# A change to a kernel

A Trainium2 kernel in raw Bass. Each change is traced through the code before it is run; then its result is given, and at the end why.

## The inputs

From the reference program:

~~~python
D_MODEL = 1024
BATCH = 1
SEQ = 256
DEPTH = 2
MIX_WIDTH = D_MODEL
GMLP_WIDTH = MIX_WIDTH // 2
N_GMLP_HEADS = 8
GMLP_HEAD_DIM = GMLP_WIDTH // N_GMLP_HEADS
CHUNK = 128
DIFF_WIDTH = MIX_WIDTH - GMLP_WIDTH
N_DIFF_HEADS = 4
DIFF_V_DIM = DIFF_WIDTH // N_DIFF_HEADS
DIFF_HEAD_DIM = DIFF_V_DIM // 2
BLOCK_Q = 128
IN_WIDTH = 2 * GMLP_WIDTH + 3 * DIFF_WIDTH
D_FF = ((8 * D_MODEL // 3 + 127) // 128) * 128
N_EXPERTS = 8
TOP_K = 2
D_FF_EXPERT = D_FF
N_DENSE = (DEPTH + 1) // 2
N_MOE = DEPTH // 2
N_MOD = 6
EPS = 1e-6
kernel_name = "hybrid_gmlp_diffattn_moe_adaln"
_drawn_inputs = setup_inputs
def setup_inputs(seed: int = 0) -> dict:
    key = jax.random.key(seed)
    ks = jax.random.split(key, 32)
    f32 = jnp.float32
    nrm = lambda k, shape, s: jax.random.normal(k, shape, f32) * s
    D = D_MODEL
    return {
        "x": nrm(ks[0], (BATCH, SEQ, D), 1.0),
        "c": nrm(ks[1], (BATCH, D), 1.0),
        "w_ada": nrm(ks[2], (DEPTH, D, N_MOD * D), 0.5 * D ** -0.5),
        "b_ada": nrm(ks[3], (DEPTH, N_MOD * D), 0.02),
        "norm1_g": 1.0 + nrm(ks[4], (DEPTH, D), 0.02),
        "norm2_g": 1.0 + nrm(ks[5], (DEPTH, D), 0.02),
        "w_in": nrm(ks[6], (DEPTH, D, IN_WIDTH), D ** -0.5),
        "w_out": nrm(ks[7], (DEPTH, MIX_WIDTH, D), MIX_WIDTH ** -0.5),
        "gmlp_vnorm_g": 1.0 + nrm(ks[8], (DEPTH, GMLP_WIDTH), 0.02),
        "gmlp_ws": nrm(ks[9], (DEPTH, N_GMLP_HEADS, CHUNK, CHUNK), CHUNK ** -0.5),
        "gmlp_bs": 1.0 + nrm(ks[10], (DEPTH, N_GMLP_HEADS, CHUNK), 0.1),
        "lam_q1": nrm(ks[11], (DEPTH, DIFF_HEAD_DIM), 0.1),
        "lam_k1": nrm(ks[12], (DEPTH, DIFF_HEAD_DIM), 0.1),
        "lam_q2": nrm(ks[13], (DEPTH, DIFF_HEAD_DIM), 0.1),
        "lam_k2": nrm(ks[14], (DEPTH, DIFF_HEAD_DIM), 0.1),
        "diff_subln_g": 1.0 + nrm(ks[15], (DEPTH, DIFF_V_DIM), 0.02),
        "ffn_w_gate": nrm(ks[16], (N_DENSE, D, D_FF), D ** -0.5),
        "ffn_w_up": nrm(ks[17], (N_DENSE, D, D_FF), D ** -0.5),
        "ffn_w_down": nrm(ks[18], (N_DENSE, D_FF, D), D_FF ** -0.5),
        "w_router": nrm(ks[19], (N_MOE, D, N_EXPERTS), D ** -0.5),
        "moe_w_gate": nrm(ks[20], (N_MOE, N_EXPERTS, D, D_FF_EXPERT), D ** -0.5),
        "moe_w_up": nrm(ks[21], (N_MOE, N_EXPERTS, D, D_FF_EXPERT), D ** -0.5),
        "moe_w_down": nrm(ks[22], (N_MOE, N_EXPERTS, D_FF_EXPERT, D), D_FF_EXPERT ** -0.5),
        "final_g": 1.0 + nrm(ks[23], (D,), 0.02),
    }
def setup_inputs(seed=0):
    import zlib
    import numpy as np
    out = dict(_drawn_inputs(seed))
    spreads = {}
    factors = {'norm1_g': 7.039,
     'norm2_g': 3.762,
     'gmlp_vnorm_g': 8.0,
     'lam_q1': 4.446,
     'lam_k1': 4.929,
     'lam_q2': 6.103,
     'lam_k2': 5.383,
     'diff_subln_g': 25.076,
     'final_g': 8.525}
    for name, (base, spread) in spreads.items():
        noise = np.random.default_rng([zlib.crc32(name.encode()), seed]).standard_normal(out[name].shape)
        drawn = base * np.exp(spread * noise) if base else spread * noise
        out[name] = __import__('jax').numpy.asarray(drawn.astype(out[name].dtype))
    for name, factor in factors.items():
        out[name] = (out[name] * factor).astype(out[name].dtype)
    return out
~~~

## The kernel

This version passes the check below. Parts that the changes do not touch are left out, as marked.

~~~python
import math
from contextlib import ExitStack
import numpy as np
import concourse.bass as bass
from concourse import mybir
from concourse.alu_op_type import AluOpType as ALU
ACT = mybir.ActivationFunctionType
AX = mybir.AxisListType
F32 = mybir.dt.float32
F32R = mybir.dt.float32r
I32 = mybir.dt.int32
U32 = mybir.dt.uint32
P = 128
# ... lines 14 to 16 left out
NT = SEQ // P
DEPTH = 2
GW = 512
NG = 8
GD = GW // NG
NH = 4
DV = 128
DH = 64
INW = 2 * GW + 3 * NH * DV
# ... lines 26 to 29 left out
CB = 512
# ... lines 31 to 55 left out
IN_ORDER = [2, 3, 4, 1, 0]
Q_AT, K_AT, V_AT, G_AT, U_AT = range(5)
# ... lines 58 to 66 left out
    for layer in range(DEPTH):
# ... lines 68 to 103 left out
def trunk(nc, t, out):
# ... lines 105 to 127 left out
    with ctx:
# ... lines 129 to 177 left out
        subln = sb("subln", [P, DV])
# ... lines 179 to 188 left out
        qT = sb("qT", [P, NH, SEQ], offset=at_mod + SH1 * D * 4)
        kT = sb("kT", [P, NH, SEQ], offset=at_mod + SC1 * D * 4)
# ... lines 191 to 194 left out
        def prob(h, m, cols):
            c0 = 3 * CB if h % 2 == 0 else 0
            return z[:, m, c0 + cols.start:c0 + cols.stop]
# ... lines 198 to 208 left out
        fT_hi_end = sb("fT_hi_end", [P, NT, FB], F32R, offset=zbase + D * 4)
        fT_lo_end = sb("fT_lo_end", [P, NT, FB], F32R, offset=zbase + D * 4 + NT * FB * 4)
        more_hi = sb("more_hi", [P, NB, SUB], F32R, offset=at_mod)
        more_lo = sb("more_lo", [P, 2, SUB], F32R, offset=at_mod + NB * SUB * 4)
        more_lo2 = sb("more_lo2", [P, SUB], F32R, offset=at_ada + 2 * NT * P * 4)
        assert (NB + 2) * SUB <= G2 * D and 2 * NT * P + SUB <= 5 * CB
        o = base
        hg = sb("hg", [P, D], offset=o); o += D * 4
        y_sb = sb("y_sb", [P, D], offset=o); o += D * 4
        put = sb("put", [P, NT * P], offset=o); o += NT * P * 4
        gate_of = sb("gate_of", [P, NT, ROUNDS_MAX * NE], offset=o); o += NT * ROUNDS_MAX * NE * 4
        logitT = sb("logitT", [NE, SEQ], offset=o); o += SEQ * 4
        tok_int = sb("tok_int", [P, 3, NT], I32, offset=o); o += 32
        tok_row = sb("tok_row", [P, 3, NT], offset=o); o += 32
        rows_of = sb("rows_of", [P, NT, ROUNDS_MAX * NE + 1, 2], F32R, offset=o); o += NT * (ROUNDS_MAX * NE + 1) * 8
        o = (o + 31) // 32 * 32
        idx = sb("idx", [P, 3], U32, offset=o); o += 32
        mT_hi_end = sb("mT_hi_end", [P, 2 * SLOTS], F32R, offset=o); o += 2 * SLOTS * 4
        mT_lo_end = sb("mT_lo_end", [P, 2 * SLOTS], F32R, offset=o); o += 2 * SLOTS * 4
        assert o <= base + 2 * KT * SEQ * 4
        o = base + 2 * KT * SEQ * 4
        m_htok = sb("m_htok", [P, NT, D], offset=o)
        rows_hi = sb("rows_hi", [P, NT, D], F32R, offset=at_w)
        rows_lo = sb("rows_lo", [P, NT, D], F32R, offset=at_w + NB * SUB * 4)
        y_pairs = [sb(f"y_pairs{a}", [P, 2, D], offset=o + a * NT * D * 4) for a in range(NT)]
        o += NT * D * 4
        r_hT = sb("r_hT", [P, KT, SEQ], offset=o)
        o += NT * D * 4
        hgT_hi = sb("hgT_hi", [P, KT, SLOTS], F32R, offset=o); o += KT * SLOTS * 4
        hgT_lo = sb("hgT_lo", [P, KT, SLOTS], F32R, offset=o); o += KT * SLOTS * 4
        slot_int = sb("slot_int", [P, P], I32, offset=o)
        raw_before = sb("raw_before", [P, P], offset=o + P * 4)
        before = sb("before", [P, P], offset=o + FB * 4)
        m_silu = sb("m_silu", [P, MB], offset=o); o += MB * 4
        m_act = sb("m_act", [P, MB], offset=o); o += MB * 4
        at_mT = at_ada + 2 * NT * P * 4 + SUB * 4
        mT_hi = sb("mT_hi", [P, MB // P * SLOTS], F32R, offset=at_mT)
        mT_lo = sb("mT_lo", [P, MB // P * SLOTS], F32R, offset=at_mT + MB // P * SLOTS * 4)
        assert at_mT + 2 * (MB // P) * SLOTS * 4 <= at_rows
        pick = sb("pick", [P, NT, SLOTS], F32R, offset=at_ada)
        pick_last = sb("pick_last", [P, NT, SLOTS], offset=at_ada + NT * SLOTS * 4)
        slot_of = sb("slot_of", [P, NT, ROUNDS_MAX * NE + 1], offset=o); o += 224
        logit = sb("logit", [P, NT, NE], offset=o); o += 64
        top = sb("top", [P, NT, 8], offset=o); o += 64
        top_i = sb("top_i", [P, NT, 8], U32, offset=o); o += 64
        top_f = sb("top_f", [P, NT, 8], offset=o); o += 64
        gap = sb("gap", [P, NT, 1], offset=o); o += 32
        e2 = sb("e2", [P, NT, 1], offset=o); o += 32
        w12 = sb("w12", [P, NT, 2], offset=o); o += 32
        wsum = sb("wsum", [P, NT, 1], offset=o); o += 32
        hit = sb("hit", [P, NT, 2, NE], offset=o); o += NT * 2 * NE * 4
        mask = sb("mask", [P, NT, NE], offset=o); o += 64
        most = sb("most", [P, ROUNDS_MAX], offset=o); o += 32
        rounds_f = sb("rounds_f", [P, ROUNDS_MAX], offset=o); o += 32
        rounds = sb("rounds", [P, 2], I32, offset=o); o += 32
        slot_no = sb("slot_no", [P, P], offset=at_rows)
        assert o <= nc.sbuf_usable_end, o
        def hi_of(s):
            if s < S_MOE:
                return w_hi[:, s % NB, :]
            b = (s - S_MOE) % NB_MOE
            return more_hi[:, b, :] if b < NB else w_hi[:, (s - NB_MOE) % NB, :]
        def lo_of(s):
            if s < S_MOE:
                return w_lo[:, s % NB, :]
            b = (s - S_MOE) % NB_MOE
            if b < NB:
                return more_lo[:, b, :] if b < 2 else more_lo2[:, :]
            return w_lo[:, (s - NB_MOE) % NB, :]
        h_rows = nc.dram_tensor("h_rows", (SEQ, D), F32, kind="Internal").ap()
        y_rows = nc.dram_tensor("y_rows", (2 * SEQ + SLOTS, D), F32, kind="Internal").ap()
        bank = [ctx.enter_context(nc.psum_tensor(f"bank{i}", [P, 512], F32)) for i in range(8)]
        def wait_quarter(engine, sems, stage, n):
            engine.wait_ge(sems[n % 2], 2 * stage + n // 2 + 1)
        def is_scale(i):
            return ADA[i][1] // 2 in (SC1, SC2)
        def mod_block(i):
            piece, half = divmod(ADA[i][1], 2)
            return mod[:, piece, CB * half:CB * half + CB]
        def in_bank(t, a):
# ... lines 289 to 294 stand in the diff
            return bank[(1, 3, 0, 2)[2 * j + a]]
        def tr_bank(i, half, a):
            if i in (1, 4):
                return bank[4 + a]
            if i == 2:
                return bank[(6, 1, 3, 0)[2 * a + half]]
            if i == 3:
                return bank[4 + 2 * a + half]
            return bank[2 + a] if half == 0 else bank[4 + a]
        def wait_rows(engine, sems, stage, a, half):
            engine.wait_ge(sems[a], 2 * stage + half + 1)
        def sum_bank(i):
            layer, j = ADA[i]
            if i < 4:
                return bank[7 - i % 2]
            if layer == 0 and (layer, j) in BESIDE_IN[layer][:3]:
                return bank[(2 * BESIDE_IN[layer].index((layer, j)) + 1) % 3]
            if (layer, j) == SUM_AFTER_FFN[1]:
                return bank[6]
            return bank[7]
        def sem(name):
            return ctx.enter_context(nc.semaphore(name))
        chunk_in = [sem(f"chunk_in{i}") for i in range(RING)]
        hi_done = sem("hi_done")
        split_done = sem("split_done")
        split_used = sem("split_used")
        sp_turn = sem("sp_turn")
        first_in = sem("first_in")
        x_in = sem("x_in")
        gain0_in = sem("gain0_in")
        gain_in = sem("gain_in")
        gain_used = sem("gain_used")
        rows_in = sem("rows_in")
        bias_in = sem("bias_in")
        bias_used = sem("bias_used")
        start_read = sem("start_read")
        silu_b_done = sem("silu_b_done")
        raw_ident_done = sem("raw_ident_done")
        ident_done = sem("ident_done")
        consts = sem("consts")
        pool_step = sem("pool_step")
        mixer_in = sem("mixer_in")
        vgain_in = sem("vgain_in")
        lam_in = sem("lam_in")
        route_in = sem("route_in")
        c_mm = sem("c_mm")
        silu_c_done = sem("silu_c_done")
        ada_mm = sem("ada_mm")
        sum_hi_done = sem("sum_hi_done")
        sum_lo_done = sem("sum_lo_done")
        ada_out = sem("ada_out")
        std_done = sem("std_done")
        h_scaled = sem("h_scaled")
        h_done = sem("h_done")
        h_own = sem("h_own")
        tr_mm = sem("tr_mm")
        tr_hi = sem("tr_hi")
        tr_lo = sem("tr_lo")
        in0_used = sem("in0_used")
        q_out = sem("q_out")
        k_out = sem("k_out")
        v_out = sem("v_out")
        g_out = sem("g_out")
        g_gelu = sem("g_gelu")
        u_out = sem("u_out")
        ws_mm = sem("ws_mm")
        ws_out = sem("ws_out")
        qk_mm = sem("qk_mm")
        qk_out_a = sem("qk_out_a")
        qk_out_v = sem("qk_out_v")
        vstat_done = sem("vstat_done")
        vstd_done = sem("vstd_done")
        vrstd_done = sem("vrstd_done")
        v_done = sem("v_done")
        vm_mm = sem("vm_mm")
        ua_done = sem("ua_done")
        v_step = sem("v_step")
        v_step2 = sem("v_step2")
        sc_mm = sem("sc_mm")
        negmax = sem("negmax")
        exp_done = sem("exp_done")
# ... lines 376 to 378 left out
        o_mm = sem("o_mm")
        o_out = sem("o_out")
# ... lines 381 to 574 left out
        def _(pool):
# ... lines 576 to 607 left out
            def v_squares(layer):
                for a in range(NT):
                    pool.wait_ge(g_gelu, NT * layer + a + 1)
                    pool.wait_ge(sc_mm, NH * (layer + 1))
# ... lines 612 to 614 left out
                pool.wait_ge(a_done, NH * (layer + 1))
# ... lines 616 to 682 left out
        def _(act):
# ... lines 684 to 688 left out
            def split_hi(s, src, like, base=0):
# ... lines 690 to 692 left out
                act.activation(like(hi_of(s)), src, ACT.Copy).then_inc(hi_done, 1)
# ... lines 694 to 724 left out
            def router_rows(a, half):
                act.wait_ge(r_mm, 2 * a + half + 1)
                act.activation(r_hT[:, 4 * half:4 * half + 4, P * a:P * a + P],
                               bank[2 * a + half][:, :].rearrange("p (k n) -> p k n", k=4), ACT.Copy).then_inc(r_out, 1)
            def tile_hi(i, a, half):
                act.wait_ge(tr_mm, 4 * i + 2 * a + half + 1)
                act.activation(hT_hi[:, 4 * half:4 * half + 4, P * a:P * a + P],
                               tr_bank(i, half, a)[:, :].rearrange("p (k n) -> p k n", k=4), ACT.Copy).then_inc(tr_hi, 1)
            def mixed_hi(i):
                for a in range(NT):
                    act.wait_ge(tr_mm, 4 * i + 2 + a + 1)
                    act.activation(hT_hi[:, 0:4, P * a:P * a + P],
                                   tr_bank(i, 1, a)[:, :].rearrange("p (k n) -> p k n", k=4),
                                   ACT.Copy).then_inc(tr_hi, 1)
            def pair_hi(i, pair):
                act.wait_ge(tr_mm, 4 * i + pair + 1)
                k0 = 4 + 2 * pair
                act.activation(hT_hi[:, k0:k0 + 2, :], bank[4 + pair][:, :].rearrange("p (k n) -> p k n", k=2),
                               ACT.Copy).then_inc(tr_hi, 1)
            ada_no = [4]
            ada_seen = [4]
            def modulation_out(before_block=None):
                upto_block = ada_no[0] if before_block is None else before_block
                for i in range(ada_seen[0], upto_block):
                    if not is_scale(i):
                        act.wait_ge(ada_mm, i + 1)
                        act.activation(mod_block(i), sum_bank(i)[:, :], ACT.Copy).then_inc(ada_out, 1)
                ada_seen[0] = max(ada_seen[0], upto_block)
            def bias(i):
# ... lines 754 to 757 left out
                act.activation(ada_bias[:, i % 2, :], b_rows[:, :], ACT.Copy, scale=ident[:, row:row + 1])\
                   .then_inc(bias_in, 1)
            def modulation_next():
                i = ada_no[0]
                ada_no[0] += 1
                modulation_out(i)
                if i + 2 < len(ADA):
                    bias(i + 2)
            def beside(i, piece):
                if i == 0 and piece == 2:
                    transposed(0, 1)
            def transposed(i, half):
                act.wait_ge(tr_mm, 4 * i + 2 * half + 1)
                act.activation(hT[:, 4 * half:4 * half + 4, 0:P],
                               tr_bank(i, half, 0)[:, :].rearrange("p (k n) -> p k n", k=4), ACT.Copy).then_inc(tr_hi, 2)
                if half == 0:
                    act.wait_ge(tr_mm, 4 * i + 2)
                    act.activation(hT[:, 0:4, P:2 * P],
                                   tr_bank(i, 0, 1)[:, :].rearrange("p (k n) -> p k n", k=4), ACT.Copy).then_inc(tr_lo, 2)
            act.wait_ge(pool_step, 3)
            then(act.activation(scratch[:, :], eps_col[:, :], ACT.Silu))
            act.wait_ge(c_mm, 1)
            act.activation(silu_c[:, :], bank[6][:, 0:KT], ACT.Silu).then_inc(silu_c_done, 1)
            def in_hi(layer, piece):
                j, half, q = IN_ORDER[piece // 4], piece // 2 % 2, piece % 2
                n = WHERE[("in", layer, j, half)]
                wait_chunk("in", n)
                split_hi(S_IN[layer] + piece, raw[:, n % RING, q * SUB:(q + 1) * SUB], flat)
            def gu_hi(b, q):
                n = WHERE[("gate", 0, b, 0)]
                wait_chunk("gate", n)
                wait_chunk("up", n + 1)
                split_hi(S_FFN + split_in_block(b, q), gu_raw(n, q), pairs)
            act.wait_ge(silu_c_done, 1)
            act.activation(silu_b[:, :, :, :], silu_c[:, :].rearrange("p (h k) -> p h k", h=2)[:, :, 0:2]
                           .unsqueeze(3).to_broadcast([P, 2, 2, P]), ACT.Copy).then_inc(silu_b_done, 1)
            act.wait_ge(ident_done, 1)
            act.wait_ge(rows_in, 16)
            bias(0)
            bias(1)
            for layer in range(DEPTH):
                if layer:
                    in_hi(layer, 0)
                    row_square(2, 0, 0)
                    row_square(2, 0, 1)
                    in_hi(layer, 1)
                    modulation_out(ada_no[0] - 1)
                    tile_hi(3, 0, 0)
                    row_square(2, 1, 0)
                    in_hi(layer, 2)
                    modulation_out()
                    tile_hi(3, 0, 1)
                    row_square(2, 1, 1)
                    tile_hi(3, 1, 0)
                    tile_hi(3, 1, 1)
                else:
                    std_of_rows(0, h_tok)
                    for i in range(2, 5):
                        bias(i)
                    transposed(0, 0)
                    bias(5)
                def block_done(t):
                    if layer == 0:
                        act.wait_ge(in0_used, 2 * (t + 1))
                    else:
                        act.wait_ge(split_used, S_IN[layer] + 4 * (t + 1))
                def evacuate(t, signal):
                    block_done(t)
                    c0 = CB * IN_ORDER[t]
                    for a in range(NT):
                        act.activation(z[:, a, c0:c0 + CB], in_bank(t, a)[:, :], ACT.Copy).then_inc(signal, 1)
                def exponentials(h):
                    st = hstat[:, h % 2, :]
                    act.wait_ge(negmax, NH * layer + h + 1)
                    if h >= 2:
                        act.wait_ge(at_mm, NH * layer + h - 1)
                    for m in range(2):
                        for a in range(NT):
                            cols = slice(0, P) if a == 0 else slice(P, 3 * P)
                            act.activation(prob(h, m, cols), score_bank(h, m)[:, cols], ACT.Exp,
                                           bias=st[:, 4 + 2 * m + a:5 + 2 * m + a], scale=DH ** -0.5,
                                           accum_out=st[:, 8 + 2 * m + a:9 + 2 * m + a]).then_inc(exp_done, 1)
                def head_out(h):
# ... lines 841 to 847 stand in the diff
                        act.wait_ge(o_out, NT * (NH * layer + h + 1))
                        act.activation(z[:, a, 4 * CB - P:4 * CB], z[:, a, c0:c0 + DV], ACT.Square,
                                       accum_out=gstat[:, 32 + NH * a + h:33 + NH * a + h]).then_inc(osq_done, 1)
                def gates_gelu():
                    for a in range(NT):
                        c0 = CB * IN_ORDER[G_AT]
                        act.wait_ge(g_out, NT * layer + a + 1)
                        act.activation(z[:, a, c0:c0 + CB], z[:, a, c0:c0 + CB], ACT.Gelu_apprx_tanh).then_inc(g_gelu, 1)
                def gate_roots():
                    act.wait_ge(vstat_done, NT * (layer + 1))
                    act.activation(gstat[:, 16:32], gstat[:, 0:16], ACT.Sqrt, bias=eps_col[:, 0:1],
                                   scale=1.0 / GD).then_inc(vstd_done, 1)
                def head_roots(pair):
                    act.wait_ge(osq_done, NT * (NH * layer + 2 * pair + 2))
                    sums = gstat[:, 32:40].rearrange("p (a h) -> p a h", a=NT)[:, :, 2 * pair:2 * pair + 2]
                    roots = gstat[:, 40:48].rearrange("p (a h) -> p a h", a=NT)[:, :, 2 * pair:2 * pair + 2]
                    act.activation(roots, sums, ACT.Sqrt, bias=eps_col[:, 0:1], scale=1.0 / DV).then_inc(ostd_done, 1)
                def u_gelu():
                    block_done(U_AT)
                    act.wait_ge(at_mm, NH * (layer + 1))
                    for a in range(NT):
                        c0 = CB * IN_ORDER[U_AT]
                        act.activation(z[:, a, c0:c0 + CB], in_bank(U_AT, a)[:, :], ACT.Gelu_apprx_tanh).then_inc(u_out, 1)
                def out_hi(piece):
                    j, half, q = out_part(piece)
                    n = WHERE[("out", layer, j, half)]
                    wait_chunk("out", n)
                    split_hi(S_OUT[layer] + piece, raw[:, n % RING, q * SUB:(q + 1) * SUB], flat)
                for piece in range(20):
                    if piece >= 4 and piece % 4 == 0 and BESIDE_IN[layer][piece // 4 - 1]:
                        if layer == 0 or piece == 4:
                            modulation_next()
                        else:
                            ada_no[0] += 1
                    if piece == 6:
                        evacuate(Q_AT, q_out)
                    if piece == 8:
                        for a in range(NT):
                            act.wait_ge(qk_mm, 4 * layer + a + 1)
                            act.activation(qT[:, :, P * a:P * a + P],
                                           qk_bank(0, a)[:, :].rearrange("p (h n) -> p h n", h=NH), ACT.Copy).then_inc(qk_out_a, 1)
                    if piece == 10:
                        evacuate(K_AT, k_out)
                    if piece == 12:
                        act.wait_ge(qk_mm, 4 * layer + NT + 2)
                        act.activation(kT[:, :, P:2 * P], qk_bank(1, 1)[:, :].rearrange("p (h n) -> p h n", h=NH),
                                       ACT.Copy).then_inc(qk_out_a, 1)
                        if layer == 0:
                            act.wait_ge(lam_dots, 1)
                            act.activation(lam_exp[:, :, :], lam_sum[:, :, :], ACT.Exp).then_inc(lam_exps, 1)
                        else:
                            then(act.activation(scratch[:, :], eps_col[:, :], ACT.Exp))
                    if piece in (14, 15):
                        exponentials(piece - 14)
                    if piece == 17:
                        exponentials(2)
                    if piece == 18:
                        if layer:
                            evacuate(G_AT, g_out)
                        exponentials(3)
                        if layer:
                            in_hi(layer, piece)
                        then(act.activation(scratch[:, :], eps_col[:, :], ACT.Gelu_apprx_tanh))
                    if piece == 19:
                        gates_gelu()
                    if layer and piece > 2 and piece != 18:
                        in_hi(layer, piece)
                    beside(3 * layer, piece)
                head_out(0)
                out_hi(0)
                head_out(1)
                then(act.activation(scratch[:, :], eps_col[:, :], ACT.Sqrt))
                if layer:
                    head_out(2)
                gate_roots()
                head_roots(0)
                out_hi(1)
                if layer == 0:
                    head_out(2)
                head_out(3)
# ... lines 928 to 962 left out
                if layer == 0:
                    for b in range(NBLK + 1):
# ... lines 965 to 972 left out
                        def hidden_hi():
                            act.wait_ge(fT_mm, b)
                            act.activation((fT_hi, fT_hi_end)[b // NBLK][:, :, :], bank[6][:, :].rearrange("p (a n) -> p a n", a=NT),
                                           ACT.Copy).then_inc(fT_hi_done, 1)
# ... lines 977 to 1002 left out
            act.activation(rows_hi[:, 0, :], m_htok[:, 0, :], ACT.Copy).then_inc(rows_hi_done, 1)
            router_rows(1, 0)
            router_rows(1, 1)
            act.activation(rows_hi[:, 1, :], m_htok[:, 1, :], ACT.Copy).then_inc(rows_hi_done, 1)
            act.wait_ge(logitT_mm, 1)
            act.activation(logitT[:, :], bank[4][0:NE, 0:SEQ], ACT.Copy).then_inc(logitT_out, 1)
            act.wait_ge(gap_done, 1)
            act.activation(e2[:, :, :], gap[:, :, :], ACT.Exp).then_inc(gexp_done, 1)
            def gathered_hi(base):
                for half in range(2):
                    act.wait_ge(ga_mm, base * 2 + (half + 1))
                    act.activation(hgT_hi[:, 4 * half:4 * half + 4, :],
                                   bank[2 + half][:, 0:4 * SLOTS].rearrange("p (k n) -> p k n", k=4),
                                   ACT.Copy).then_inc(ga_hi, 1)
            def expert_out(turn):
                act.wait_ge(y_free, turn + 1)
                act.wait_ge(split_used, turn * EXPERT_SPLITS + S_MOE)
                for half in range(2):
                    act.activation(y_sb[0:SLOTS, CB * half:CB * half + CB], bank[half][0:SLOTS, :], ACT.Copy)\
# ... lines 1022 to 1041 left out
            act.activation(hg[0:SLOTS, 0:CB], bank[2][0:SLOTS, :], ACT.Copy).then_inc(first_rows, 1)
# ... lines 1043 to 1045 left out
            def turn(i, last):
# ... lines 1047 to 1052 left out
                def hidden_hi(b):
                    act.wait_ge(m_tm, blocks + (b + 1))
                    cols = M_WIDTH[b] // P * SLOTS
                    act.activation((mT_hi, mT_hi_end)[b // (MBLK - 1)][:, :], bank[6][:, 0:cols], ACT.Copy).then_inc(m_th, 1)
# ... lines 1057 to 1061 left out
                def first_rows_scaled(a):
                    act.wait_ge(yg_in[a], 16)
                    for half in range(2):
                        cols = slice(CB * half, CB * half + CB)
                        act.activation(y_pairs[a][:, 0, cols], y_pairs[a][:, 0, cols], ACT.Copy,
                                       scale=w12[:, a, 0:1]).then_inc(first_half, 1)
                for b in range(MBLK):
# ... lines 1069 to 1077 left out
                    if last and b == 2:
                        act.wait_ge(put_mm, 1)
                        act.activation(put[0:SLOTS, :], bank[7][0:SLOTS, 0:NT * P], ACT.Copy).then_inc(put_done, 1)
# ... lines 1081 to 1099 left out
        def _(dve):
# ... lines 1101 to 1256 left out
            for layer in range(DEPTH):
# ... lines 1258 to 1265 left out
                def copy_block(t, signal):
                    block_done(t)
                    c0 = CB * IN_ORDER[t]
                    for a in range(NT):
                        dve.tensor_copy(z[:, a, c0:c0 + CB], in_bank(t, a)[:, :]).then_inc(signal, 1)
# ... lines 1271 to 1298 left out
                def head_max(h):
                    st = hstat[:, h % 2, :]
                    dve.wait_ge(sc_mm, NH * layer + h + 1)
# ... lines 1302 to 1308 left out
                def head_maps(h):
                    st = hstat[:, h % 2, :]
                    dve.wait_ge(exp_done, 4 * (NH * layer + h + 1))
# ... lines 1312 to 1321 left out
                def head_turned(h):
                    dve.wait_ge(at_mm, NH * layer + h + 1)
                    if h >= 2:
                        dve.wait_ge(o_mm, NH * layer + h - 1)
                    if h == 1:
                        dve.wait_ge(sc_mm, NH * (layer + 1))
# ... lines 1328 to 1332 left out
                def keys_copied():
                    dve.wait_ge(qk_mm, 4 * layer + NT + 1)
                    dve.tensor_copy(kT[:, :, 0:P], qk_bank(1, 0)[:, :].rearrange("p (h n) -> p h n", h=NH))\
# ... lines 1336 to 1397 left out
                def heads_scaled(pair):
                    dve.wait_ge(ostd_done, 2 * layer + pair + 1)
                    dve.wait_ge(o_out, NT * (NH * layer + 2 * pair + 2))
# ... lines 1401 to 1403 left out
                    for a in range(NT):
                        for h in (2 * pair, 2 * pair + 1):
                            oh = z[:, a, 2 * GW + DV * h:2 * GW + DV * h + DV]
                            dve.scalar_tensor_tensor(out=oh, in0=oh, scalar=gstat[:, 48 + NH * a + h:49 + NH * a + h],
# ... lines 1408 to 1711 left out
        def _(pe):
# ... lines 1713 to 1737 left out
                pe.matmul(bank[7 - i % 2][:, :], ones_r[:, :].bitcast(F32), ada_acc[:, i % 2, :], start=False, stop=True)\
                  .then_inc(ada_mm, 1)
            def ada_sum():
                i = ada_no[0]
                ada_no[0] += 1
                layer, j = ADA[i]
                pe.wait_ge(ada_out, i - (1 if ADA[i] == SUM_AFTER_FFN[1] else 0))
                if i in SUM_SPLIT:
                    pe.wait_ge(sum_lo_done, SUM_SPLIT.index(i) + 1)
                    pe.matmul(sum_bank(i)[:, :], ones_r[:, :], sum_hi[:, :], start=True, stop=False)
                    pe.matmul(sum_bank(i)[:, :], ones_r[:, :], sum_lo[:, i % 2, :], start=False, stop=True)\
                      .then_inc(ada_mm, 1)
                else:
                    pe.wait_ge(split_done, taken(WHERE[("ada", layer, j, 1)], 1))
                    pe.matmul(sum_bank(i)[:, :], ones_r[:, :].bitcast(F32), ada_acc[:, i % 2, :], start=True, stop=True)\
                      .then_inc(ada_mm, 1)
            def keep_warm(n, b=7):
                for _ in range(n):
                    pe.matmul(bank[b][:, :].rearrange("p (g n) -> p g n", g=4), ones_r[:, :],
                              ones_r[:, :].unsqueeze(1).to_broadcast([P, 4, P]), start=True, stop=True)
            def transposes(i, half, src, ready):
                for a in range(NT):
                    ready(a)
                    for k in range(4):
                        last = pe.transpose(tr_bank(i, half, a)[:, P * k:P * k + P], src(a, 4 * half + k), ident[:, :])
                    last.then_inc(tr_mm, 1)
            def h_transposes(i, norm_no, half):
                transposes(i, half, lambda a, k: h_tok[:, a, P * k:P * k + P],
                           lambda a: wait_quarter(pe, (h_done, h_own), norm_no, 2 * half + a))
            def tile_turned(i, a, half):
                wait_rows(pe, (h_done, h_own), i - 1, a, half)
                for k in range(4):
                    last = pe.transpose(tr_bank(i, half, a)[:, P * k:P * k + P],
                                        h_tok[:, a, P * (4 * half + k):P * (4 * half + k) + P], ident[:, :])
                last.then_inc(tr_mm, 1)
            def turned(layer, part):
                for a in range(NT):
                    for h in range(NH):
                        c0 = 2 * GW + NH * DV * part + DV * h
                        last = pe.transpose(qk_bank(part, a)[:, P * h:P * h + P], z[:, a, c0:c0 + DV], ident[:, :])
                    last.then_inc(qk_mm, 1)
            pe.wait_ge(ident_done, 1)
            pe.wait_ge(first_in, 16)
            pe.transpose(bank[6][:, 0:KT], c_rows[:, :], ident[0:KT, 0:KT]).then_inc(c_mm, 1)
            pe.wait_ge(consts, 4)
            pe.wait_ge(silu_b_done, 1)
            for n in range(4):
                for half in range(2):
                    if (n, half) == (3, 1):
                        h_transposes(0, 0, 0)
                    ada_first(n, half)
                if n < 3:
                    first_sum(n)
            for layer in range(DEPTH):
                if layer:
                    ada_sum()
                    tile_turned(3, 0, 0)
                    ada_sum()
                def scores(h):
                    for a in range(NT):
                        for m in range(2):
                            dst = score_bank(h, m)
                            cols = slice(0, P) if a == 0 else slice(P, 3 * P)
                            rows = slice(DH * m, DH * m + DH)
                            pe.matmul(dst[:, cols], qT[rows, h, P * a:P * a + P], kT[rows, h, 0:P * (a + 1)],
                                      start=(a == 0), stop=False, skip_group_check=True)
                    for m in range(2):
                        ends = score_bank(h, m)[:, :].rearrange("p (a n) -> p a n", a=NT)[:, :, 0:P]
                        last = pe.matmul(ends, ident_r[:, :], future[:, :].unsqueeze(1).to_broadcast([P, NT, P]),
                                         start=False, stop=True, skip_group_check=True)
                    last.then_inc(sc_mm, 1)
                def head_map(h):
                    pe.wait_ge(a_done, NH * layer + h + 1)
                    if h:
                        pe.wait_ge(at_out, NH * layer + h)
                    for i in range(3):
                        last = pe.transpose(bank[7][:, P * i:P * i + P], prob(h, 0, slice(P * i, P * i + P)), ident[:, :])
                    last.then_inc(at_mm, 1)
                def head_values(h):
                    pe.wait_ge(at_out, NH * layer + h + 1)
# ... lines 1818 to 1829 stand in the diff
                    for half in range(2):
                        for g in range(4):
                            last = pe.transpose(bank[4 + half][:, P * g:P * g + P], ws_raw[:, 4 * half + g, :], ident[:, :])
                        last.then_inc(ws_mm, 1)
                def bank_free(t, a):
                    done = (q_out, k_out, v_out, g_out)
                    if a == 0 and t >= 2:
                        pe.wait_ge(done[t - 2], NT * (layer + 1))
                    if a == 1 and t >= 1:
                        pe.wait_ge(done[t - 1], NT * layer + 1)
                def heads_turned(pair):
                    pe.wait_ge(ob_done, NT * (NH * layer + 2 * pair + 2))
                    for kk in range(2):
                        for a in range(NT):
                            c0 = 2 * GW + P * (2 * pair + kk)
                            last = pe.transpose(bank[4 + pair][:, SEQ * kk + P * a:SEQ * kk + P * a + P],
                                                z[:, a, c0:c0 + P], ident[:, :])
                    last.then_inc(tr_mm, 1)
                def direct(t, sub, a, kk):
                    n = WHERE[("in", 0, IN_ORDER[t], sub // 2)]
                    k = 2 * sub + kk
                    c0 = CB * (k % 4)
                    return pe.matmul(in_bank(t, a)[:, :], hT[:, k, P * a:P * a + P], raw[:, n % RING, c0:c0 + CB],
                                     start=(k == 0), stop=(k == KT - 1))
                def split_piece(piece, t, sub, a, rows=None):
                    s = S_IN[layer] + piece
                    pe.wait_ge(split_done, taken(WHERE[("in", layer, IN_ORDER[t], sub // 2)], sub % 2))
                    products = []
                    for kk in range(2):
                        k = 2 * sub + kk
                        cols = slice(CB * kk, CB * kk + CB)
                        products.append((in_bank(t, a)[:, :], hT_hi[:, k, P * a:P * a + P],
                                         hT_lo[:, k, P * a:P * a + P], hi_of(s)[:, cols], lo_of(s)[:, cols],
                                         k == 0, k == KT - 1))
                    if rows is not None:
                        pe.wait_ge(tr_hi, 4 * 3 + rows)
                        return hi_then_lo(products, tr_lo, 4 * 3 + rows)
                    three(*products[0])
                    if (piece, a) == (19, 1):
                        heads_turned(0)
                    return three(*products[1])
                if layer:
                    split_piece(0, 0, 0, 0, 1)
                    tile_turned(3, 0, 1)
                    split_piece(1, 0, 1, 0)
                    split_piece(2, 0, 2, 0, 2)
                    pe.wait_ge(ada_out, ada_no[0])
                    tile_turned(3, 1, 0)
                    tile_turned(3, 1, 1)
                    split_piece(0, 0, 0, 1, 3).then_inc(split_used, 1)
                    split_piece(1, 0, 1, 1).then_inc(split_used, 1)
                    split_piece(2, 0, 2, 1, 4).then_inc(split_used, 1)
                for piece in range(20):
                    t, sub = piece // 4, piece % 4
                    if layer == 0 and sub == 1 and t in (1, 2, 3):
                        pe.wait_ge((q_out, k_out, v_out)[t - 1], NT)
                        ada_sum()
                    if layer and piece == 7:
                        ada_sum()
                    if piece == (3 if layer else 7):
                        mixer_turned()
                    if piece == 5:
                        pe.wait_ge(q_out, NT * (layer + 1))
                        turned(layer, 0)
                    if piece == 9:
                        pe.wait_ge(k_out, NT * (layer + 1))
                        pe.wait_ge(ws_out, 2 * (layer + 1))
                        turned(layer, 1)
                    if piece == 10:
                        pe.wait_ge(qk_out_a, 3 * (layer + 1))
                        pe.wait_ge(qk_out_v, layer + 1)
                        scores(0)
                        scores(1)
                    if piece == 13:
                        pe.wait_ge(exp_done, 4 * (NH * layer + 1))
                        scores(2)
                    if piece == 14:
                        pe.wait_ge(ada_out, ada_no[0])
                        head_map(0)
                    if piece == 15:
                        pe.wait_ge(exp_done, 4 * (NH * layer + 2))
# ... lines 1911 to 1951 left out
                def mix_tile(a, k):
                    c0 = P * k if k < 4 else 2 * GW + P * (k - 4)
                    return z[:, a, c0:c0 + P]
                def out_piece(piece, tiles=range(NT), rows=None):
# ... lines 1956 to 1958 left out
                    if piece == 0:
                        pe.wait_ge(o_out, NT * NH * (layer + 1))
# ... lines 1961 to 1980 left out
                if BESIDE_IN[layer][3]:
                    pe.wait_ge(at_out, NH * (layer + 1))
# ... lines 1983 to 1988 left out
                pe.wait_ge(at_out, NH * (layer + 1))
# ... lines 1990 to 2266 left out
~~~

## The check

Each version is built for the chip and then run in the instruction-level simulator with its race detector on. The run must end, and the outputs must be finite and agree with the reference within bounds. A version can fail by a data race, a semaphore race, a deadlock, NaN or inf, wrong values, a read of memory that it has not written, or a refusal by the build. The simulator fills memory that was never written with NaN and refuses most reads of bytes that still belong to an earlier tile.

## Change 1, to the kernel above

~~~diff
--- before.py
+++ after.py
@@ -289,6 +289,8 @@
             return bank[(2 * t + a) % 3]
         def score_bank(h, m):
             return bank[3 + 2 * (h % 2) + m]
+        def head_bank(h, a):
+            return bank[(1, 3)[h % 2]][:, DV * a:DV * a + DV]
         def qk_bank(part, a):
             return bank[(3, 6, 4, 5)[2 * part + a]]
         def out_bank(j, a):
@@ -841,7 +843,7 @@
                     act.wait_ge(o_mm, NH * layer + h + 1)
                     for a in range(NT):
                         c0 = 2 * GW + DV * h
-                        act.activation(z[:, a, c0:c0 + DV], bank[1][:, DV * a:DV * a + DV], ACT.Copy,
+                        act.activation(z[:, a, c0:c0 + DV], head_bank(h, a), ACT.Copy,
                                        scale=first_share(h)[:, a:a + 1]).then_inc(o_out, 1)
                     for a in range(NT):
                         c0 = 2 * GW + DV * h
@@ -1818,12 +1820,14 @@
                     pe.wait_ge(v_out, NT * (layer + 1))
                     v0 = 2 * GW + 2 * NH * DV + DV * h
                     pe.wait_ge(g_out, NT * (layer + 1))
-                    if h:
-                        pe.wait_ge(o_out, NT * (NH * layer + h))
+                    if h == 1:
+                        pe.wait_ge(exp_done, 4 * (NH * layer + 3))
+                    if h > 1:
+                        pe.wait_ge(o_out, NT * (NH * layer + h - 1))
                     turned_map = (aT, aT_odd)[h % 2]
-                    pe.matmul(bank[1][:, 0:DV], turned_map[:, 0:P], z[:, 0, v0:v0 + DV], start=True, stop=True)
-                    pe.matmul(bank[1][:, DV:2 * DV], turned_map[:, P:2 * P], z[:, 0, v0:v0 + DV], start=True, stop=False)
-                    pe.matmul(bank[1][:, DV:2 * DV], turned_map[:, 2 * P:3 * P], z[:, 1, v0:v0 + DV],
+                    pe.matmul(head_bank(h, 0), turned_map[:, 0:P], z[:, 0, v0:v0 + DV], start=True, stop=True)
+                    pe.matmul(head_bank(h, 1), turned_map[:, P:2 * P], z[:, 0, v0:v0 + DV], start=True, stop=False)
+                    pe.matmul(head_bank(h, 1), turned_map[:, 2 * P:3 * P], z[:, 1, v0:v0 + DV],
                               start=False, stop=True).then_inc(o_mm, 1)
                 def mixer_turned():
                     pe.wait_ge(mixer_in, 48 * (layer + 1))
~~~

### Trace

1. The hunks, in diff order.
   - A new helper `head_bank(h, a)` gives columns `DV*a` to `DV*a+DV` of bank 1 for even heads and of bank 3 for odd heads.
   - `head_out` (ACT) reads through that helper instead of always reading `bank[1]`. Semaphores `o_mm` and `o_out` keep their counts.
   - `head_values` (PE) replaces the wait `o_out >= NT*(NH*layer+h)` for h = 1..3. For h = 1 it is `exp_done >= 4*(NH*layer+3)`, and for h > 1 it is `o_out >= NT*(NH*layer+h-1)`.
   - The three matmuls of `head_values` write `head_bank(h, 0)` and `head_bank(h, 1)`.

2. Shapes and legality. `bank[i]` is [128, 512] fp32, so `head_bank` is [128, 128] at columns 0..127 or 128..255. This is the same shape and offset as before, inside one 2 KiB bank. TensorE writes PSUM and ScalarE reads it, both of which are allowed. The helper's argument order is (h, a) at every call. No SBUF tile or PSUM bank is added, so no space sum is needed.

3. Accumulation in one bank. Tile 0 is a single matmul with start and stop. Tile 1 starts, then adds. The Trainium skill's PSUM page says a first matmul clears the written bits of the whole bank in the quadrants it touches, but not the data. Tile 0 has finished its group before tile 1's start, so nothing is lost. In bank 3 the start likewise clears bits left by the scores. No group there may still be open: `scores(2)` ends with `stop=True` over columns 0..127 and 256..383, and later additions to it do not exist. The finite result of tile 0 survives the second start.

4. Is bank 3 still being read when head 1 is written? Scores use `bank[3 + 2*(h%2) + m]`, so heads 0 and 2 use banks 3 and 4, while heads 1 and 3 use 5 and 6. The last score user of bank 3 is head 2.
   - `exponentials` adds 4 to `exp_done` per head, in head order 0, 1, 2, 3 at pieces 14, 15, 17 and 18. In layer 0 the wait is for 12, and in layer 1 for 4*(4+3) = 28. Both are the value after head 2's fourth activation.
   - ACT is the only printed incrementer and its queue is strict FIFO, so 12 means that both reads of bank 3 by head 2 are finished.
   - VectorE reads the same bank for the maximum in `head_max(2)`. ACT waits `negmax >= NH*layer+3` before the first exponential of head 2, so that read lies behind the same chain. The body of `head_max` is partly left out; the exponential's bias depends on its result.

5. Does `scores(2)` come before `head_values(1)` on PE? It is issued at piece 13. `head_values(1)` waits for `at_out >= NH*layer+2`, which follows `head_map(1)`, and even `head_map(0)` is issued only at piece 14. So scores cannot overwrite head 1's output later in the layer.

6. Head 2 and bank 1. Its wait is `o_out >= 2*(4*layer+1)`: 2 in layer 0 and 10 in layer 1. Each `head_out` adds NT = 2, one per tile, so 2 means both reads of head 0 are done. Head 0 is the previous user of bank 1.
   Head 3 and bank 3: the wait is 2*(4*layer+2), which is 4 or 12, reached after both reads of head 1. Each wait therefore names the head two back, which is the head that shares the bank.

7. Head 0 has no new wait. It takes bank 1 after `g_out >= NT*(layer+1)`. `in_bank(3, 1)` is bank (6+1)%3 = 1 and `in_bank(4, a)` is banks 2 and 0, so the gates block is the last input block in bank 1. This is unchanged.

8. Other users of bank 3. `qk_bank(0, 0)` is bank 3, and its reader `qk_out_a` is waited for before `scores(0)`. `tr_bank(0, 0, 1)` and `tr_bank(2, 1, 0)` use bank 3 outside this stretch. `out_bank(0, 1)` is bank 3 and `out_bank(0, 0)` is bank 1. `out_piece(0)` waits `o_out >= NT*NH*(layer+1)`, which is 8 then 16, all head outputs read. The PE queue places this ahead of its matmuls, so both banks are covered. `heads_turned` uses banks 4 and 5; `head_map` uses bank 7.

9. Could the gating matmul (`vm_mm`) or a `keep_warm` call use bank 3 here? Those lines are in the parts left out, and their bank cannot be read. The printed default of `keep_warm` is bank 7. The printed `at_out >= NH*(layer+1)` wait shortly before them protects bank 7. No printed line puts either in bank 3.

10. Can the new wait deadlock? In ACT's program, `exponentials(2)` at piece 17 precedes `head_out(0)`, which follows the piece loop. The old wait for head 1 demanded `head_out(0)`, so the new one is met strictly earlier. The waits for heads 2 and 3 are each lower by 2. Every wait is weaker, so no cycle can appear that was absent before.

11. What did the old waits protect besides the bank?
    - The old wait before head 1 also implied that head 3's exponentials were done. Any PE write to banks 5 or 6 between heads 1 and 2 would now need its own cover. After head 2, `o_out` of head 0 gives it again. The final `at_out` wait gives it through `a_done` and `exp_done`. `heads_turned(0)` waits for `ob_done >= NT*(NH*layer+2)`, which lies behind the head outputs.
    - `aT` and `aT_odd` are reused two heads apart, and `head_turned` on DVE waits `o_mm >= NH*layer+h-1` for h >= 2. For h = 2 that is head 0's matmuls done and for h = 3 head 1's. PE running a head further ahead does not disturb this.

12. SBUF effects. `head_out(h)` writes `z` columns 1024+128h, and its squares go to columns 1920..2047. `prob` for even heads spans 1536..1919 and for odd heads 0..383. `head_values` reads values at 2048 and up. None meet, so running PE one head earlier adds no overlap. `o_mm` and `o_out` still rise monotonically, each from one printed engine, so no wait can be met by a foreign increment.

13. Weighing. The riskiest new access is head 1's write to bank 3, closed by `exp_done` at 12 and 28 together with the `negmax` wait before it. The next is the output projection in bank 3, closed by `o_out` in `out_piece(0)`. The remaining doubt is a user of bank 3 or bank 1 in the unprinted PE lines. The printed lines show no fault, so the forecast is a pass.

Verdict before the run: it passes the check (chance of passing: 86 in 100).

### Result

The version passed the check. It also gave the right result on a Trainium2 chip.

## Why change 1 passed

A near version failed with a data race:

~~~text
PsumBankConflict: PSUM bank conflict (core 0): Activation READ(bank1) and the earlier PE WRITE(bank1) both use PSUM bank 1, partitions 0-31, and nothing orders them: the earlier instruction is PE instruction #175 and engine Activation is only synchronized with PE instructions through #165.
Prior Instruction I-4979 :  PE Matmult out=[dt.float32@bank1_set+384:[[512, 128], [1, 128]]] in=[dt.float32@z_77_set+4736:[[5120, 128], [1, 128]], dt.float32@aT_odd_95_set+256:[[384, 128], [1, 128]]] start_tensor_calc=False stop_tensor_calc=True tile_size=(128, 128) tile_position=(0, 0)  update:S[o_mm]++1
[cut]
~~~

From that version to this one:

~~~diff
--- before.py
+++ after.py
@@ -291,6 +291,5 @@
             return bank[3 + 2 * (h % 2) + m]
         def head_bank(h, a):
-            c0 = DV * (NT * (h % 2) + a)
-            return bank[1][:, c0:c0 + DV]
+            return bank[(1, 3)[h % 2]][:, DV * a:DV * a + DV]
         def qk_bank(part, a):
             return bank[(3, 6, 4, 5)[2 * part + a]]
@@ -1822,4 +1821,6 @@
                     v0 = 2 * GW + 2 * NH * DV + DV * h
                     pe.wait_ge(g_out, NT * (layer + 1))
+                    if h == 1:
+                        pe.wait_ge(exp_done, 4 * (NH * layer + 3))
                     if h > 1:
                         pe.wait_ge(o_out, NT * (NH * layer + h - 1))
~~~

The easiest break is head 1's output landing in a bank still in use. `head_bank` puts it in bank 3, where `scores(2)` wrote. `if h == 1: pe.wait_ge(exp_done, 4 * (NH * layer + 3))` waits for 12, then 28. ACT reaches that after head 2's four exponentials, two of which are its last bank 3 reads. DVE's maximum precedes them through `negmax`.

Heads two apart share a bank, and `pe.wait_ge(o_out, NT * (NH * layer + h - 1))` waits for both reads of that earlier head.

The near version placed odd heads in bank 1 too, at columns 256 to 511, with no wait for h = 1. Its message names a PE write at `bank1_set+384`, with `aT_odd` and z offset 4736 = 2560 + 2176, which is head 1, tile 1. ACT's read of bank 1 is synchronized only through PE #165, not #175. It is likely `head_out(0)`, since the cut message does not name the read's columns.

Different columns do not help. The message checks bank and partitions, and the Trainium skill's PSUM page states the same rule by bank and 32-partition quadrant. The old `o_out` wait at h = 1 had ordered this pair. Now the parity split removes it, and the `exp_done` wait covers bank 3. The `exp_done` wait without the split: not run.

The trace in hindsight. The forecast was right. Step 4 decided it, with steps 5 and 6 completing the bank order. One step is false: step 8 says "`tr_bank(0, 0, 1)` and `tr_bank(2, 1, 0)` use bank 3", but for i = 2 the index is 2*0+1 = 1 of `(6, 1, 3, 0)`, so bank 1; bank 3 is `tr_bank(2, 0, 1)`. The verdict did not hang on it. Steps 4, 9 and 11 rested partly on left-out lines: the body of `head_max`, the gating matmul and `keep_warm` calls, and the source of `ob_done`. The pass settles those doubts for the simulator, and the chip's right result agrees.

To carry over. When a PSUM output is double-buffered to drop a wait, check that the two copies lie in different banks, not merely different columns, and that the new bank's last readers are waited for before its first write.
